# A change to a kernel

A Trainium2 kernel in raw Bass. Each change is traced through the code before it is run; then its result is given, and at the end why.

## The inputs

From the reference program:

~~~python
D_MODEL = 1024
BATCH = 1
SEQ = 128
DEPTH = 1
DEC_BATCH = 1
DEC_SEQ = 1024
PAST_LEN = 128
GRID_W = 64
H_A = 8
DK_A = 128
DV_A = 128
D_QK = H_A * DK_A
D_VA = H_A * DV_A
CHUNK = 64
CONV_K = 4
CONV_PAD_L = 2
D_B = 1024
NB_B = 8
BW_B = D_B // NB_B
LRU_C = 8.0
EPS = 1e-6
OFF_QKV = 2 * D_QK + D_VA
OFF_ZA = OFF_QKV + D_VA
OFF_XB = OFF_ZA + D_B
OFF_ZB = OFF_XB + D_B
IN_COLS = OFF_ZB + 4 * H_A
kernel_name = 'hybrid_gdn_rglru_prefix_diffusion_step'
~~~

The reference program's inputs, by name, type and shape:

~~~text
x_prompt: float32 [1, 128, 1024]
x_sample: float32 [1, 1024, 1024]
state_a_fwd: float32 [1, 1, 8, 128, 128]
state_a_bwd: float32 [1, 1, 8, 128, 128]
state_b_fwd: float32 [1, 1, 1024]
state_b_bwd: float32 [1, 1, 1024]
c: float32 [1, 1024]
c_ctx: float32 [1024]
norm_w: float32 [1, 1024]
w_mod: float32 [1, 1024, 3072]
b_mod: float32 [1, 3072]
w_in: float32 [1, 1024, 6176]
conv_a_w: float32 [1, 4, 3072]
conv_a_b: float32 [1, 3072]
a_log_fwd: float32 [1, 8]
dt_bias_fwd: float32 [1, 8]
a_log_bwd: float32 [1, 8]
dt_bias_bwd: float32 [1, 8]
onorm_a_w: float32 [1, 128]
conv_b_w: float32 [1, 4, 1024]
conv_b_b: float32 [1, 1024]
lru_wa_fwd: float32 [1, 8, 128, 128]
lru_ba_fwd: float32 [1, 1024]
lru_wx_fwd: float32 [1, 8, 128, 128]
lru_bx_fwd: float32 [1, 1024]
lru_lambda_fwd: float32 [1, 1024]
lru_wa_bwd: float32 [1, 8, 128, 128]
lru_ba_bwd: float32 [1, 1024]
lru_wx_bwd: float32 [1, 8, 128, 128]
lru_bx_bwd: float32 [1, 1024]
lru_lambda_bwd: float32 [1, 1024]
w_proj_a: float32 [1, 1024, 1024]
w_proj_b: float32 [1, 1024, 1024]
w_gate: float32 [1, 1024, 2048]
b_gate: float32 [1, 2048]
w_out: float32 [1, 1024, 1024]
final_norm_w: float32 [1024]
~~~

## The kernel

This version passes the check below. Parts that the changes do not touch are left out, as marked.

~~~python
from contextlib import ExitStack
import concourse.bass as bass
import numpy as np
from concourse import mybir
F32 = mybir.dt.float32
F32R = mybir.dt.float32r
ALU = mybir.AluOpType
ACT = mybir.ActivationFunctionType
AX = mybir.AxisListType
P = 128
D = 1024
KT = D // P
H = 8
CTX, LAT = 128, 1024
TOK = CTX + LAT
NT = TOK // P
TG = 3
NG = NT // TG
GW = TG * P
DIRS = 2
NI = NT * DIRS
# ... lines 22 to 26 left out
RAW = PAD_L + CTX + GAP + LAT + 1
CONV = RAW - GAP
# ... lines 29 to 31 left out
PA_CONV = 0
PA_NORM = 120
PB = 128
PB_LRU = PB
PB_GATE = PB + 88
# ... lines 37 to 39 left out
G_NEGCUM, G_BETA, G_EXPCUM, G_EXPREST, G_EXPALL = range(5)
GR_NEGCUM, GR_EXPCUM = range(2)
# ... lines 42 to 50 left out
class Resident:
    def __init__(self, nc, ctx):
        sb = lambda name, shape, dt=F32: ctx.enter_context(nc.sbuf_tensor(name, shape, dt))
        self.ident = sb("ident", [P, P + 1])
        self.par = sb("par", [P, 3 * P])
# ... lines 56 to 61 stand in the diff
        self.newb = sb("new_state_b_cols", [P, DIRS, H])
    def column(self, kind, h, d, t):
        return self.gates[:, kind, d, h, t:t + 1]
class Shared:
    def __init__(self, nc, ctx):
        sb = lambda name, shape, dt=F32: ctx.enter_context(nc.sbuf_tensor(name, shape, dt))
# ... lines 68 to 70 left out
        with nc.sbuf_tensor("o_w_hi4", [P, D], F32R) as self.hi4, nc.sbuf_tensor("o_w_lo4", [P, D], F32R) as self.lo4:
# ... lines 72 to 87 left out
def keep_busy(pe, out, ident, n):
    for _ in range(n):
        pe.matmul(out, ident, ident, start=True, stop=True)
# ... lines 91 to 100 left out
def gate_weights_in(sp, A, W, i):
    for k, name in enumerate(("lru_wa_fwd", "lru_wx_fwd", "lru_wa_bwd", "lru_wx_bwd")):
        sp.dma_start(W.gw[:, k, :], A[name][0, i]).then_inc(W.sems["gw_in"], 16)
def front_stage(nc, R, A, oa, rows, decay_rows, gate_rows, W):
    with ExitStack() as ctx:
# ... lines 106 to 110 left out
        B = 32
        Q = P // B
        BB = B * B
        wst, whi, wlo, dt = W.wst[:, 0], W.whi, W.wlo, W.dt
        R.gates = sb("gates", [P, 5, DIRS, H, NT])
        k2 = sb("d_k", [P, 2, CONV])
        q2 = sb("d_q", [P, CONV])
        v2 = sb("d_v", [P, CONV])
        row2 = sb("d_row2", [P, RAW])
        cb_ = sb("d_cb", [P, CONV])
        kn = sb("d_kn", [P, NT, P])
        vt = sb("d_vt", [P, NT, P])
        umat = sb("d_u", [P, NI, P])
        w1 = sb("d_w1", [P, NI, P])
        w2 = sb("d_w2", [P, NI, P])
        kq = sb("d_kq", [P, NI, P])
        with nc.sbuf_tensor("wg_hl", [P, KT, 8 * H], F32R) as wghl:
            pass
        wghi, wglo = wghl[:, :, 0:4 * H], wghl[:, :, 4 * H:8 * H]
        qg = sb("d_qg", [P, DIRS, NT, P])
# ... lines 131 to 137 stand in the diff
        tri, ones_, gfeat, dec_rows = (kqf[:, 0:512], kqf[:, 512:640], kqf[0:8 * H, 640:640 + TOK],
                                       kqf[0:HT, 640 + TOK:NI * P].rearrange("p (a c) -> p a c", a=4))
        qgf = qg[:, :, :, :].rearrange("p d t c -> p (d t c)")
        rows_in_ = qgf[:, 512:896].rearrange("p (a c) -> p a c", a=3)
        graw = qgf[:, 896:1184].rearrange("p (t n) -> p t n", t=NT)
        gam = qgf[:, 1184:1328].rearrange("p (d h t) -> p d h t", d=DIRS, h=H)
# ... lines 144 to 154 stand in the diff
        gain = sb("gain", [P, 2, KT])
        shift = sb("shift", [P, 2, KT])
        ss, ms, rstd = (sb(n, [P, NT]) for n in ("ss", "ms", "rstd"))
# ... lines 158 to 175 left out
        bank = [ctx.enter_context(nc.psum_tensor(f"db{i}", [P, 512], F32)) for i in range(8)]
# ... lines 177 to 185 left out
        vinv = lambda d, t: (w1, w2)[d][:, d * NT + t, :]
        einv = lambda d, t: (w2, w1)[d][:, d * NT + t, :]
        rc = (slice(0, 3 * B), slice(B, P))
        S = {n: sem("d_" + n) for n in (
            "w_in", "w_hi", "w_lo",  "proj_mm", "proj_out", "clear", "taps", "tap0", "silu", "sq_q", "ssq_mm", "ssq",
            "kt", "ssk", "kn", "ssk4", "nc", "root", "kk", "u", "bf", "bb", "bin", "uz", "x_set", "t1", "t2",
# ... lines 192 to 198 stand in the diff
        S["oa_store"], S["st_store"] = W.sems["oa_store"], W.sems["st_store"]
        w_in = A["w_in"][0].rearrange("(k p) n -> p k n", p=P)
        conv_a = A["conv_a_w"][0].rearrange("a (r p) -> (a r) p", p=P)
        row1 = lambda name: A[name][0].rearrange("(r p) -> r p", p=P)
        bcast = lambda name: A[name].broadcast_to([P, H])
        sources = [
            (0, 0, conv_a, 96), (0, 96, row1("conv_a_b"), 24), (0, 120, row1("norm_w"), KT),
            (1, 0, A["conv_b_w"][0].rearrange("a (r p) -> (a r) p", p=P), 32), (1, 32, row1("conv_b_b"), 8),
# ... lines 207 to 210 left out
            (2, 0, A["c_ctx"].rearrange("(r p) -> r p", p=P), 8), (2, 8, row1("c"), 8),
            (2, 16, A["state_b_fwd"][0, 0].rearrange("(r p) -> r p", p=P), 8),
            (2, 24, A["state_b_bwd"][0, 0].rearrange("(r p) -> r p", p=P), 8),
            (2, 32, row1("b_mod")[0:2 * KT, :], 2 * KT),
        ]
        small = [(dtb[:, 0, :], bcast("dt_bias_fwd")), (dtb[:, 1, :], bcast("dt_bias_bwd")),
# ... lines 217 to 222 stand in the diff
        PRE, PERW = 3, 4
        X1 = PRE + PERW * (H - 1) + 3
        STEPS = NT
        block_of = lambda h, c: PRE + PERW * h + (c if h < H - 1 or c < 2 else 2)
        column_of = [D, 0, 2 * D]
        for h_ in range(H):
            column_of += ([c * D + (h_ + 1) * P for c in QKV] if h_ < H - 1 else [4 * D, 5 * D]) + [3 * D + h_ * P]
        column_of.append(4 * D + P)
        def low_done(eng, j):
            h, c = divmod(j - PRE, PERW)
            if j == X1:
                eng.wait_ge(S["w_lo"], PRE + 2 * H + 1)
            elif j < PRE or c < 2 or j == 0:
                eng.wait_ge(S["w_lo"], j + 1 if j < PRE else PRE + 2 * h + c + 1)
            else:
                eng.wait_ge(S["w_lod"], 2 * h + c - 1)
        def proj_bank(gi):
            return bank[{NG: 1, NG + 1: 6, NG + 2: 7, 2 * NG: 0}.get(gi, 6 + gi % 2)]
        x_bank = lambda t, a: bank[6 - t % 2 * 2 + a]
# ... lines 242 to 249 left out
        def back_parts(level):
            return ((0, NT),) if level == 1 else ((0, 5), (5, NT))
# ... lines 252 to 258 stand in the diff
            return bank[(0, 1, 3)[n % NG]]
        def front_sync(sp):
            def load(j):
                if j:
                    low_done(sp, j - 1)
                sp.dma_start(wst[:, :, :], w_in[:, :, column_of[j]:column_of[j] + P]).then_inc(S["w_in"], 16)
            def decay_in(h):
                for d in range(DIRS):
                    src = decay_rows[GR_NEGCUM * DIRS + d, h * NT:(h + 1) * NT, :].rearrange("t p -> (t p)").unsqueeze(0)
                    sp.dma_start(dt[:, d * NT:(d + 1) * NT, :].rearrange("p t c -> p (t c)"),
                                 src.broadcast_to([P, NT * P])).then_inc(S["gr_in"], 16)
            def state_in(h):
                if h:
                    sp.wait_ge(S["ov"], h * STEPS * DIRS)
                for d, name in enumerate(("state_a_fwd", "state_a_bwd")):
                    sp.dma_start(state[:, d, :], A[name][0, 0, h]).then_inc(S["st_in"], 16)
            def store_branch(h):
                sp.wait_ge(S["fin"], (h + 1) * NF)
                sp.dma_start(oa[h * P:(h + 1) * P, :], cc).then_inc(S["oa_store"], 16)
# ... lines 278 to 308 stand in the diff
            for dst, src in consts:
                sp.dma_start(dst, src).then_inc(S["consts_in"], 16)
            load(2)
            load(3)
# ... lines 313 to 316 left out
            def gate_rows_in(ks):
                for k in ks:
                    if k == 0:
                        sp.wait_ge(S["taps"], 3 * H)
# ... lines 321 to 328 left out
            for h in range(H):
# ... lines 330 to 349 left out
                for d in (1, 0):
# ... lines 351 to 353 left out
                    src = decay_rows[GR_EXPCUM * DIRS + d, h * NT + 1:(h + 1) * NT, :].rearrange("t p -> (t p)")
                    sp.dma_start(qg[:, d, 1:NT, :].rearrange("p t c -> p (t c)"),
                                 src.unsqueeze(0).broadcast_to([P, LAT])).then_inc(S[f"eg_in{d}"], 16)
# ... lines 357 to 373 left out
                for d, name in enumerate(("new_af", "new_ab")):
                    sp.dma_start(A[name][0, 0, h], state0[:, d, :]).then_inc(S["st_store"], 16)
            low_done(sp, X1)
            sp.dma_start(W.wst[:, 0], w_in[:, :, 5 * D + P:5 * D + 2 * P]).then_inc(W.sems["w_in1"], 16)
            store_branch(H - 1)
            sp.wait_ge(S["gl_out"], 16)
        def front_gpsimd(pool):
            pool.memset(rows_in_, 0.0).then_inc(S["rows_zero"], 1)
# ... lines 382 to 384 left out
            for t in range(NT):
                pool.wait_ge(S["x_sq"], t + 1)
                pool.tensor_scalar(ms[:, t:t + 1], ss[:, t:t + 1], 1.0 / D, EPS, ALU.mult, ALU.add).then_inc(S["x_ms"], 1)
                pool.wait_ge(S["x_ms"], t + 1)
                pool.tensor_tensor(rstd[:, t:t + 1], ms[:, t:t + 1], half[:, 0, t:t + 1], ALU.pow
                                   ).then_inc(S["x_rstd"], 1)
# ... lines 391 to 394 left out
            def low(j):
                pool.wait_ge(S["w_hi"], j + 1)
                pool.tensor_tensor(wlo[:, j % 2], wst[:, :, :], whi[:, j % 2].bitcast(F32),
                                   ALU.subtract).then_inc(S["w_lo"], 1)
# ... lines 399 to 405 left out
            def set_identity(h):
# ... lines 407 to 411 left out
                pool.memset(xmat, 0.0).then_inc(S["x_set"], 1)
                pool.wait_ge(S["x_set"], 2 * h + 1)
# ... lines 414 to 426 stand in the diff
            select_decays(0)
            for h in range(H):
# ... lines 429 to 438 left out
                pool.wait_ge(S["bf"], (h + 1) * Q)
                pool.wait_ge(S["bb"], (h + 1) * Q)
# ... lines 441 to 445 left out
                pool.wait_ge(S["uz"], (h + 1) * Q)
# ... lines 447 to 471 left out
        def front_scalar(act):
            def high(j):
                act.wait_ge(S["w_in"], 16 * j + 16)
                if j >= 2:
                    act.wait_ge(S["proj_mm"], (j - 1) * NG)
                act.activation(whi[:, j % 2], wst[:, :, :], ACT.Copy).then_inc(S["w_hi"], 1)
            def evac(j, g, dst):
                gi = j * NG + g
                act.wait_ge(S["proj_mm"], gi + 1)
                for at, lo, hi in spans(g):
                    ins = act.activation(dst[:, at:at + hi - lo], proj_bank(gi)[:, lo:hi], ACT.Copy)
# ... lines 483 to 514 left out
            def first_tap(h, s):
                dst, c, src = (k2[:, h % 2, :], v2[:, :], q2[:, :])[s], QKV[s], row_of(h - 1, s)
                par = lambda a: R.par[:, PA_CONV + (a * 3 + c) * H + h:PA_CONV + (a * 3 + c) * H + h + 1]
# ... lines 518 to 525 left out
                act.activation(dst, src[:, 0:CONV], ACT.Identity, scale=par(0), bias=par(4)).then_inc(S["tap0"], 1)
            def silu(h, s):
                act.wait_ge(S["taps"], order(h, s) + 1)
                dst = (k2[:, h % 2, :], v2[:, :], q2[:, :])[s]
                act.activation(dst, dst, ACT.Silu).then_inc(S["silu"], 1)
            def silu_value(h, half):
                cs = (slice(0, HALF_ROW), slice(HALF_ROW, CONV))[half]
                act.wait_ge(S["taps"], order(h, 1) + 1)
                ins = act.activation(v2[:, cs], v2[:, cs], ACT.Silu)
                if half:
                    ins.then_inc(S["silu"], 1)
            def square_q(h):
                act.wait_ge(S["silu"], order(h, 2) + 1)
                act.activation(cb_[:, :], q2[:, :], ACT.Square).then_inc(S["sq_q"], 1)
# ... lines 540 to 544 left out
            def branch_sums(h):
# ... lines 546 to 548 left out
                for t in range(NT):
                    src = kacc[:, 0, :] if t == 0 else bank[(t - 1) // 4][:, (t - 1) % 4 * P:((t - 1) % 4 + 1) * P]
                    act.activation(cb_[:, t * P:(t + 1) * P], src, ACT.Square, accum_out=sso[:, t:t + 1]
                                   ).then_inc(S["osq"], 1)
            def branch_scale(h):
                act.wait_ge(S["ro"], h + 1)
                for t in range(NT):
                    src = kacc[:, 0, :] if t == 0 else bank[(t - 1) // 4][:, (t - 1) % 4 * P:((t - 1) % 4 + 1) * P]
                    act.activation(kacc[:, t, :], src, ACT.Copy, scale=ro[:, t:t + 1]).then_inc(S["kacc"], 1)
            def z_silu(h):
                act.wait_ge(S["proj_out"], (block_of(h, 3) + 1) * NG)
                z = row_of(h, 3)[:, PAD_L:PAD_L + CONV]
                act.activation(z, z, ACT.Silu).then_inc(S["z2"], 1)
            act.dma_start(R.ident[:, :], A["consts"][:, M_ID * P:(M_ID + 1) * P + 1]).then_inc(S["ident_in"], 16)
            act.wait_ge(S["c_done"], 1)
            act.activation(sct[:, :], craw[:, :, :].rearrange("p a k -> p (a k)"), ACT.Tanh, scale=0.5
                           ).then_inc(S["sil_c_t"], 1)
            def normalise(t):
# ... lines 567 to 597 stand in the diff
            act.wait_ge(S["clear"], 5)
            for g in range(NG):
                act.wait_ge(S["proj_mm"], g + 1)
                for at, lo, hi in spans(g):
                    ins = act.activation(row_of(-1, 0)[:, at:at + hi - lo], bank[2 + g][:, lo:hi], ACT.Copy)
                ins.then_inc(S["proj_out"], 1)
            high(2)
            evac(1, 0, row_of(-1, 2))
            act.wait_ge(S["gates_raw"], 1)
            act.activation(gu, gt, ACT.Exp, scale=-1.0).then_inc(S["act_exp"], 1)
            act.activation(ea[:, :, :], alog[:, :, :], ACT.Exp).then_inc(S["act_exp"], 1)
            act.wait_ge(S["gates_raw"], 2)
            act.activation(lu[:, :], lr[:, :], ACT.Exp, scale=-1.0).then_inc(S["act_exp"], 1)
# ... lines 611 to 613 left out
            for d in range(DIRS):
                act.activation(R.gates[:, G_BETA, d].rearrange("p h t -> p t h"),
                               graw[:, :, (2 * d + 1) * H:(2 * d + 2) * H], ACT.Tanh, scale=0.5).then_inc(S["act_th"], 1)
# ... lines 617 to 620 left out
            act.activation(flat(G_NEGCUM), bank[2][:, 0:NI * H], ACT.Copy, scale=-1.0).then_inc(S["cum_exp"], 1)
# ... lines 622 to 634 left out
            for h in range(H):
                last = h == H - 1
                for t in range(NT):
                    if t % TG == 0:
                        act.wait_ge(S["kt"], h * NG + t // TG + 1)
                    act.activation(kn[:, t, :], bank[2 + t // TG][:, t % TG * P:(t % TG + 1) * P], ACT.Square,
                                   accum_out=ssk[:, t:t + 1]).then_inc(S["ssk"], 1)
# ... lines 642 to 727 left out
                for s in range(STEPS):
# ... lines 729 to 738 left out
                    if s == 0:
                        for d in range(DIRS):
# ... lines 741 to 743 left out
                            act.activation(state0[:, d, :], bank[2 + 2 * d][:, P:2 * P], ACT.Copy).then_inc(S["st0"], 1)
                        act.wait_ge(S["ov"], (h * STEPS + 1) * DIRS)
                        act.activation(kacc[:, 0, :], bank[0][:, 0:P], ACT.Copy).then_inc(S["o0"], 1)
# ... lines 747 to 769 left out
        def front_tensor(pe):
            ident = R.ident[:, 0:P]
            ones = R.ident[:, P:P + 1]
            def project(j, g, ks=range(KT)):
# ... lines 774 to 779 left out
                ts = slice(g * GW, (g + 1) * GW)
# ... lines 781 to 785 left out
            def turned(out, src, g):
                for t in range(TG * g, TG * (g + 1)):
                    mm = pe.transpose(out[:, t % TG * P:(t % TG + 1) * P], src(t), ident)
# ... lines 789 to 791 left out
                    pe.wait_ge(S["kacc"], (h + 1) * NT)
                turned(out, lambda t: kacc[:, t, :], g).then_inc(S["ot"], 1)
# ... lines 794 to 847 stand in the diff
                    mm = pe.matmul(bank[2 + g][:, 0:GW], whi[:, 0, k, :], R.hlo[:, k, ts], start=False, stop=(k == KT - 1))
                    if k == KT - 1:
                        mm.then_inc(S["proj_mm"], 1)
                for g in range(NG):
# ... lines 852 to 857 stand in the diff
            for t in range(NT):
                mm = pe.transpose(gate_parts(t), gfeat[:, t * P:(t + 1) * P], R.ident[0:8 * H, 0:8 * H])
# ... lines 860 to 885 left out
            for h in range(H):
# ... lines 887 to 901 left out
                pe.wait_ge(S["kn"], h * NG + 1)
                gram(1, bank[2])
                pe.wait_ge(S["kn"], h * NG + 2)
                gram(2, bank[3])
                pe.wait_ge(S["kn"], h * NG + 3)
# ... lines 907 to 1065 left out
        def front_vector(dve):
# ... lines 1067 to 1071 left out
            def conv(h, s, taps):
# ... lines 1073 to 1075 left out
                for a in taps:
# ... lines 1077 to 1081 left out
                    else:
                        ins = dve.scalar_tensor_tensor(out=dst, in0=src[:, a:a + CONV], scalar=par(a),
# ... lines 1084 to 1088 left out
            def value_tap(h, a, half):
                par = R.par[:, PA_CONV + (a * 3 + QKV[1]) * H + h:PA_CONV + (a * 3 + QKV[1]) * H + h + 1]
# ... lines 1091 to 1095 left out
                ins = dve.scalar_tensor_tensor(out=v2[:, c0:c1], in0=row_of(h - 1, 1)[:, a + c0:a + c1], scalar=par,
# ... lines 1097 to 1099 left out
                elif half:
                    ins.then_inc(S["taps"], 1)
            def lru_tap(a):
                par = lambda at: R.par[:, PB_LRU + at * H:PB_LRU + at * H + 1]
                if a == 0:
                    dve.wait_ge(S["proj_out"], (block_of(H - 1, 0) + 1) * NG)
                    dve.wait_ge(S["kqt"], H * NG * DIRS)
                    ins = dve.tensor_scalar(W.xc, rows[:, 0, 0:CONV], par(0), par(4), ALU.mult, ALU.add)
                else:
                    dve.wait_ge(S["tap_x"], a)
                    ins = dve.scalar_tensor_tensor(out=W.xc, in0=rows[:, 0, a:a + CONV], scalar=par(a), in1=W.xc,
                                                   op0=ALU.mult, op1=ALU.add)
                ins.then_inc(S["tap_x" if a < TAPS - 1 else "xtaps"], 1)
# ... lines 1113 to 1117 left out
            def branch_out(h, g):
                dve.wait_ge(S["z2"], h + 1)
# ... lines 1120 to 1124 left out
            def low(j):
                dve.wait_ge(S["w_hi"], j + 1)
                dve.tensor_tensor(wlo[:, j % 2], wst[:, :, :], whi[:, j % 2].bitcast(F32),
                                  ALU.subtract).then_inc(S["w_lod"], 1)
            dve.wait_ge(S["c_t"], 1)
            dve.tensor_copy(craw[:, :, :].rearrange("p a k -> p (a k)"), bank[4][:, 0:2 * KT]).then_inc(S["c_done"], 1)
            dve.wait_ge(S["sil_c_t"], 1)
            dve.wait_ge(S["c_done"], 1)
# ... lines 1133 to 1136 left out
            xt = R.xt
            for t in range(NT):
                dve.wait_ge(S["x_t"], t + 1)
                for half_ in range(2):
                    ins = dve.tensor_copy(xt[:, 4 * half_:4 * half_ + 4, t * P:(t + 1) * P], v3(x_bank(t, half_)[:, :]))
                ins.then_inc(S["x_e"], 1)
            dve.wait_ge(S["rows_t"], 1)
            dve.tensor_copy(R.par[:, :], bank[4][:, 0:3 * P]).then_inc(S["par_done"], 1)
            dve.wait_ge(S["par_done"], 1)
            dve.tensor_scalar(R.par[:, PB + 40:PB + 72], R.par[:, PB + 40:PB + 72], 0.5, None, ALU.mult)
            dve.tensor_scalar(R.par[:, B_SCALE:B_SCALE + KT], R.par[:, B_SCALE:B_SCALE + KT], 1.0, None, ALU.add)
            link(dve.tensor_scalar(R.par[:, PB_GATE:PB_GATE + 16], R.par[:, PB_GATE:PB_GATE + 16], 0.5, None,
# ... lines 1149 to 1188 stand in the diff
            dve.tensor_copy(graw[:, 0:NT - 1, :], parts[:, :, 0:4 * H])
            link(dve.tensor_copy(graw[:, NT - 1, :], bank[5][:, 0:4 * H]))
            dve.tensor_tensor(graw[:, 0:NT - 1, :], graw[:, 0:NT - 1, :], parts[:, :, 4 * H:8 * H], ALU.add)
# ... lines 1192 to 1195 left out
            for d in range(DIRS):
                ins = dve.tensor_tensor(gx[:, :, d, :], graw[:, :, 2 * d * H:(2 * d + 1) * H],
# ... lines 1198 to 1221 left out
            for d in range(DIRS):
                ins = dve.tensor_tensor(gam[:, d], sp_[:, :, d, :].rearrange("p t h -> p h t"),
                                        ea[:, d, :].unsqueeze(2).broadcast_to([P, H, NT]), ALU.mult)
            ins.then_inc(S["gates_raw"], 1)
# ... lines 1226 to 1376 left out
def tail_stage(nc, R, A, oa, ob, gb, gate_rows, rows, W, F, x1_out):
    with ExitStack() as ctx:
# ... lines 1379 to 1385 left out
        with nc.sbuf_tensor("l_tg", [P, 4, CONV], F32) as tg:
# ... lines 1387 to 1390 left out
        with ExitStack() as early:
            eb = lambda name, shape, dt=F32R: early.enter_context(nc.sbuf_tensor(name, shape, dt))
# ... lines 1393 to 1395 left out
        with ExitStack() as early:
            eb = lambda name, shape: early.enter_context(nc.sbuf_tensor(name, shape, F32))
            a = eb("l_a", [P, DIRS, CONV])
            th = eb("l_th", [P, DIRS, CONV])
            z2 = eb("l_z2", [P, TOK])
# ... lines 1401 to 1407 left out
        ss = sb("o_ss", [P, 2])
# ... lines 1409 to 1412 left out
        bank = [ctx.enter_context(nc.psum_tensor(f"mb{i}", [P, 512], F32)) for i in range(8)]
# ... lines 1414 to 1420 left out
        HALF = D // 2
# ... lines 1422 to 1425 left out
        S = {n: sem("t_" + n) for n in (
            "mm", "xz_out", "gate", "gate_t", "fold", "nb", "scaled", "gb_out0", "gb_out1", "o_in0", "o_in1", "o_in2",
# ... lines 1428 to 1435 stand in the diff
            "tile": ("wg_lo", 1), "mix": ("g_mm", 1), "mix_hi": ("g_row", NG), "mix_lo": ("g_t", 1),
            "gate_in": ("c_in", 32), "half": ("g_copy", 1), "y_end": ("act_exp", 3), "ss_end": ("dve_w", 2),
            "fin_end": ("act_ln", 2), "store_end": ("consts_in", 32), "y": ("act_th", DIRS), "ss": ("gates_raw", 3),
# ... lines 1439 to 1443 left out
        w_in = A["w_in"][0].rearrange("(k p) n -> p k n", p=P)
# ... lines 1445 to 1488 left out
        par = lambda at, i: R.par[:, PB_LRU + at * H + i:PB_LRU + at * H + i + 1]
# ... lines 1490 to 1501 left out
            def load(j):
                if j >= 2:
                    sp.wait_ge(S["w_lo"], was["w_lo"] + j - 1)
                sp.dma_start(wst[:, slot(j), :, :], source(stream[j])).then_inc(S[f"w_in{j % 2}"], 16)
# ... lines 1506 to 1614 left out
                    pool.tensor_tensor(ss[:, c], ss_end[:, 0:1], ss_end[:, 1:2], ALU.add).then_inc(S["ss"], 1)
# ... lines 1616 to 1622 left out
            def high(item):
                j = place[item]
                act.wait_ge(S[f"w_in{j % 2}"], 16 * (j // 2 + 1))
                if item == 1:
                    act.wait_ge(S["x1_mm"], 1)
                elif 2 <= item < NB:
                    act.wait_ge(S["mm"], (item - 1) * NG)
                elif item == NB:
                    act.wait_ge(S["store"], was["store"] + 16 * H)
                    act.wait_ge(S["gb_out0"], 16 * KT // 2)
                    act.wait_ge(S["gb_out1"], 16 * KT // 2)
                elif item >= NB + KT - 2:
                    act.wait_ge(S["mm"], (item - KT + 1) * NG)
                act.activation(whi_of(item), wst[:, slot(j)], ACT.Copy).then_inc(S["w_hi"], 1)
# ... lines 1637 to 1870 left out
                dve.tensor_tensor(gwl[:, :, :], gw[:, :, :], gwh[:, :, :].bitcast(F32), ALU.subtract).then_inc(S["gw_lo"], 1)
# ... lines 1872 to 1992 left out
def build(nc, A):
# ... lines 1994 to 1996 left out
    decay_rows = nc.dram_tensor("decay_rows", (2 * DIRS, HT, P), F32, kind="Internal").ap()
    gate_rows = nc.dram_tensor("gate_rows", (2, D), F32, kind="Internal").ap()
    with ExitStack() as ctx:
        R = Resident(nc, ctx)
        rows = ctx.enter_context(nc.sbuf_tensor("padded_rows", [P, 2, RAW], F32))
        W = Shared(nc, ctx)
# ... lines 2003 to 2050 left out
~~~

## The check

Each version is built for the chip and then run in the instruction-level simulator with its race detector on. The run must end, and the outputs must be finite and agree with the reference within bounds. A version can fail by a data race, a semaphore race, a deadlock, NaN or inf, wrong values, a read of memory that it has not written, or a refusal by the build. The simulator fills memory that was never written with NaN and refuses most reads of bytes that still belong to an earlier tile. The race detector takes semaphore waits and drains, with what follows from them, as order. Queue order serves between TensorE's matmuls and transposes, except in the row-tile case below; on another engine it does not order a compute instruction's write after an earlier compute instruction's read, whatever the distance. It also counts as data races, when nothing orders them, two engines on one PSUM bank and 32-partition quadrant, reads included; two matmuls from different row tiles of one tiling mode into one bank and quadrant; and two Pool instructions in which different Q7 cores both read or both write the same 16 partitions, the cores being counted from each operand's start partition. A wait on an engine's compute instruction covers its earlier compute instructions. Most reads of SBUF or PSUM bytes last written under another tensor's name are refused, padding included.

## Change 1, to the kernel above

~~~diff
--- before.py
+++ after.py
@@ -56,6 +56,8 @@
         with nc.sbuf_tensor("xt", [P, KT, TOK], F32) as self.xt:
             pass
         self.hhi = sb("h_hi", [P, KT, TOK], F32R)
+        with nc.sbuf_tensor("x_rows", [P, NT, D], F32) as self.xin:
+            pass
         self.hlo = sb("h_lo", [P, KT, TOK], F32R)
         self.gates = None
         self.rate = sb("lru_rate", [P, 2, DIRS, H])
@@ -131,7 +133,6 @@
         flat_of = lambda v: v[:, :, :].rearrange("p t c -> p (t c)")
         hf = flat_of(umat).rearrange("p (a c) -> p a c", a=2)
         xsq = hf[:, 0, 0:D]
-        x = (flat_of(w1)[:, 0:D], flat_of(w1)[:, D:2 * D], flat_of(w2)[:, 0:D], flat_of(w2)[:, D:2 * D])
         xn = (flat_of(dt)[:, 0:D], flat_of(dt)[:, D:2 * D])
         kqf = flat_of(kq)
         wg = kqf[:, 640 + TOK:896 + TOK].rearrange("p (k n) -> p k n", k=KT)
@@ -144,11 +145,14 @@
         gx = qgf[:, 1328:1472].rearrange("p (t d h) -> p t d h", t=NT, d=DIRS)
         gu, gw, gl, gr, gt = (qgf[:, 1472 + 144 * i:1616 + 144 * i] for i in range(5))
         temp = W.wst[:, 1].rearrange("p k n -> p (k n)")
-        wmod = (flat_of(kn)[:, 0:D], flat_of(vt)[:, 0:D], temp[:, 0:D], cb_[:, 0:D])
+        wmod = (flat_of(w1)[:, 0:D], flat_of(w1)[:, D:2 * D], flat_of(w2)[:, 0:D], flat_of(w2)[:, D:2 * D],
+                flat_of(kn)[:, 0:D], flat_of(vt)[:, 0:D], temp[:, 0:D], cb_[:, 0:D],
+                q2[:, 0:D], k2[:, 0, 0:D], k2[:, 1, 0:D], v2[:, 0:D], kqf[:, 640:640 + D],
+                flat_of(kn)[:, 0:D], flat_of(vt)[:, 0:D], cb_[:, 0:D])
         wlast = (k2[:, 0, 0:D], v2[:, 0:D], cb_[:, 0:D])
         NL = len(wlast)
-        modrow = k2[0:2, :, :].rearrange("p a c -> p (a c)")
-        crow = v2[0:2 * KT, 0:P]
+        modrow = row2[:, 200:712].rearrange("p (a c) -> p a c", a=2)
+        crow = row2[0:2 * KT, 720:848]
         sc = sb("silu_c", [P, 2, KT])
         sct = sb("silu_c_tanh", [P, 2 * KT])
         craw = sb("c_cols", [P, 2, KT])
@@ -192,7 +196,7 @@
             "w1d", "w1p", "w2c", "w2p", "w_lod", "tz", "vt_mm", "vt", "kq_mm", "kqt", "mt", "mt_out", "it", "it_out", "eg_in0", "eg_in1",
             "qg", "gr_in", "dsel", "dexp", "st_in", "p1", "vnu", "p2", "vk", "vn", "p3", "st", "st0", "ov",
             "consts_in", "rows_in", "small_in", "rows_zero", "c_in", "c_t", "c_done", "sil_c_t", "silu_c", "ident_in", "wm0", "wm1",
-            "wm2", "wm3", "x0", "x1", "x2", "x3", "wg_in", "mod_row2", "rows_t", "par_done", "mod_k", "mod_row", "mod_t", "mod", "x_sq", "x_ms", "x_rstd", "x_n", "x_t",
+            "wm2", "wm3", "x0", "x1", "x2", "x3", "wg_in", "h_fa", "rows_t", "par_done", "mod_k", "mod_row", "mod_t", "mod", "x_sq", "x_ms", "x_rstd", "x_n", "x_t",
             "x_e", "wg_hi", "wg_lo", "h_f", "h_hi", "h_lo", "g_mm", "g_row", "g_t", "g_copy", "act_exp", "dve_w", "act_ln",
             "act_th", "gates_raw", "beta", "cum_mm", "cum_exp", "dec_t", "dec_copy", "dec_out", "gl_in0", "gl_in1", "gl_in2", "gl_mm",
             "gl_bias", "gl_row", "gl_out", "o0", "osq", "osum", "ro", "kacc", "z2", "ot", "fin", "own", "tap_x", "xtaps", "vtap", "it_dve", "w1c")}
@@ -217,6 +221,7 @@
                  (alog[:, 0, :], bcast("a_log_fwd")), (alog[:, 1, :], bcast("a_log_bwd"))]
         consts = [(tri, A["consts"][:, 0:M_ID * P]), (ones_, A["consts"][:, M_ONE * P:NM * P])]
         NW, NX = 4, 4
+        NOWN = 13
         B_SHIFT, B_SCALE = PC + 32, PC + 40
         order = lambda h, s: 3 * h + ((0, 2, 1)[s] if h == 0 else s)
         QKV = (1, 2, 0)
@@ -252,7 +257,9 @@
         def mod_rows(i):
             return slice(i * B, i * B + 2)
         def mod_bank(half_):
-            return bank[(5, 1)[half_]]
+            return bank[(2, 0)[half_]]
+        def rows_done(k, g=NG - 1):
+            return k + (NG - 1) * ((k + 3) // 4) + (g + 1 if k % 4 == 0 else 1)
         def gate_parts(t):
             return bank[0][:, t * 8 * H:(t + 1) * 8 * H] if t < NT - 1 else bank[5][:, 0:8 * H]
         def mt_bank(n):
@@ -278,31 +285,44 @@
             def x_load(t):
                 src = A["x_prompt"][0] if t == 0 else A["x_sample"][0, (t - 1) * P:t * P, :]
                 if t >= NX:
-                    sp.wait_ge(S["x_n"], t - NX + 1)
-                sp.dma_start(x[t % NX], src).then_inc(S[f"x{t % NX}"], 16)
+                    sp.wait_ge(S[f"x{t % NX}"], 16 * (t // NX))
+                sp.dma_start(R.xin[:, t, :], src).then_inc(S[f"x{t % NX}"], 16)
             def mod_load(n):
+                half_, k = divmod(n, KT)
                 if n >= NW:
-                    sp.wait_ge(S["mod_k"], n - NW + 1)
-                sp.dma_start(wmod[n % NW], A["w_mod"][0, n // 2 * P:(n // 2 + 1) * P, n % 2 * D:(n % 2 + 1) * D]
+                    sp.wait_ge(S[f"wm{n % NW}"], 16 * (n // NW))
+                if n >= NOWN:
+                    sp.wait_ge(S["mod_k"], KT)
+                src = A["w_mod"][0, k * P:(k + 1) * P, 0:2 * D].rearrange("p (a c) -> p a c", a=2)
+                sp.dma_start(wmod[n].rearrange("p (a c) -> p a c", a=2), src[:, :, half_ * 512:(half_ + 1) * 512]
                              ).then_inc(S[f"wm{n % NW}"], 16)
+            def small_rows_in(part):
+                for c, r, src, n in sources[part * 9:(part + 1) * 9]:
+                    sp.dma_start(rows_in_[r:r + n, c, :], src).then_inc(S["rows_in"], 16)
             for a, src in enumerate((A["c_ctx"], A["c"][0])):
                 sp.dma_start(crow[a * KT:(a + 1) * KT, :], src.rearrange("(k p) -> k p", p=P)).then_inc(S["c_in"], 16)
             x_load(0)
             x_load(1)
+            mod_load(0)
+            x_load(2)
+            x_load(3)
+            mod_load(1)
             sp.wait_ge(S["rows_zero"], 1)
-            for t in range(KT):
-                mod_load(2 * t)
-                mod_load(2 * t + 1)
-                for n in range(2 * t + 2, min(2 * t + 4, NT)):
-                    x_load(n)
-                if t in (1, 2):
-                    for c, r, src, n in sources[(t - 1) * 9:t * 9]:
-                        sp.dma_start(rows_in_[r:r + n, c, :], src).then_inc(S["rows_in"], 16)
-                elif t == 3:
-                    load(0)
-                elif t == 4:
-                    sp.dma_start(wg, A["w_in"][0, :, 6 * D:6 * D + 4 * H].rearrange("(k p) n -> p k n", p=P)
-                                 ).then_inc(S["wg_in"], 16)
+            small_rows_in(0)
+            x_load(4)
+            x_load(5)
+            mod_load(2)
+            small_rows_in(1)
+            x_load(6)
+            x_load(7)
+            mod_load(3)
+            x_load(8)
+            load(0)
+            mod_load(4)
+            sp.dma_start(wg, A["w_in"][0, :, 6 * D:6 * D + 4 * H].rearrange("(k p) n -> p k n", p=P)
+                         ).then_inc(S["wg_in"], 16)
+            for n in range(5, 2 * KT):
+                mod_load(n)
             load(1)
             for dst, src in small:
                 sp.dma_start(dst, src).then_inc(S["small_in"], 16)
@@ -414,13 +434,12 @@
                 pool.memset(xmat[:, 0:BB:B + 1], 1.0).then_inc(S["x_set"], 1)
             def clear_tail(h):
                 pool.memset(temp[:, 0:BB].rearrange("p (b n) -> p b n", n=B)[:, :, NI:B], 0.0).then_inc(S["tz"], 1)
-            low(0)
-            pool.wait_ge(S["x_t"], NT)
+            pool.wait_ge(S["mod_k"], 4)
             pool.memset(w1[:, :, :], 0.0).then_inc(S["clear"], 1)
             pool.memset(w2[:, :, :], 0.0).then_inc(S["clear"], 1)
-            pool.wait_ge(S["mod_k"], 2 * KT)
+            low(0)
+            pool.wait_ge(S["mod_k"], KT)
             clear_tail(0)
-            pool.wait_ge(S["h_lo"], 5)
             low(1)
             low(2)
             low(3)
@@ -567,31 +586,46 @@
                 act.wait_ge(S["x_rstd"], t + 1)
                 if t >= 2:
                     act.wait_ge(S["x_t"], t - 1)
-                act.activation(xn[t % 2], x[t % NX], ACT.Copy, scale=rstd[:, t:t + 1]).then_inc(S["x_n"], 1)
+                act.activation(xn[t % 2], R.xin[:, t, :], ACT.Copy, scale=rstd[:, t:t + 1]).then_inc(S["x_n"], 1)
             for t in range(NT):
                 act.wait_ge(S[f"x{t % NX}"], 16 * (t // NX + 1))
                 if t:
                     act.wait_ge(S["x_sq"], t)
-                act.activation(xsq, x[t % NX], ACT.Square, accum_out=ss[:, t:t + 1]).then_inc(S["x_sq"], 1)
+                act.activation(xsq, R.xin[:, t, :], ACT.Square, accum_out=ss[:, t:t + 1]).then_inc(S["x_sq"], 1)
                 if t:
                     normalise(t - 1)
             normalise(NT - 1)
             high(0)
             act.wait_ge(S["wg_in"], 16)
             act.activation(wghi, wg, ACT.Copy).then_inc(S["wg_hi"], 1)
-            act.wait_ge(S["mod_k"], 2 * KT)
-            for i in (2, 3):
-                act.activation(modrow[:, i * 512:(i + 1) * 512], bank[i][mod_rows(i), :], ACT.Copy).then_inc(S["mod_row2"], 1)
             act.wait_ge(S["x_sq"], NT)
-            for g in range(NG):
-                act.wait_ge(S["h_f"], g + 1)
-                act.activation(R.hhi[:, 0, g * GW:(g + 1) * GW], hf[:, 0, g * GW:(g + 1) * GW], ACT.Copy
-                               ).then_inc(S["h_hi"], 1)
-            for k in range(1, KT):
-                act.wait_ge(S["h_f"], NG + k)
-                act.activation(R.hhi[:, k, :], hf[:, k % 2, :], ACT.Copy).then_inc(S["h_hi"], 1)
-                if k == 1:
-                    high(1)
+            def high_rows(k):
+                if k % 4:
+                    act.wait_ge(S["h_f"], rows_done(k))
+                    act.activation(R.hhi[:, k, :], hf[:, k % 2, :], ACT.Copy).then_inc(S["h_hi"], 1)
+                    return
+                for g in range(NG):
+                    ts = slice(g * GW, (g + 1) * GW)
+                    act.wait_ge(S["h_f"], rows_done(k, g))
+                    act.activation(R.hhi[:, k, ts], hf[:, k % 2, ts], ACT.Copy).then_inc(S["h_hi"], 1)
+            def latent_rows(k):
+                if k >= 2:
+                    act.wait_ge(S["h_lo"], k - 1)
+                act.activation(hf[:, k % 2, CTX:TOK], R.xt[:, k, CTX:TOK], ACT.Identity, scale=gain[:, 1, k:k + 1],
+                               bias=shift[:, 1, k:k + 1]).then_inc(S["h_fa"], 1)
+            high_rows(0)
+            latent_rows(1)
+            act.wait_ge(S["h_fa"], 1)
+            high_rows(1)
+            high_rows(2)
+            high_rows(3)
+            high_rows(4)
+            latent_rows(5)
+            act.wait_ge(S["h_fa"], 2)
+            high_rows(5)
+            high_rows(6)
+            high(1)
+            high_rows(7)
             for g in range(NG):
                 act.wait_ge(S["g_mm"], 1)
                 act.activation(gfeat[:, g * GW:(g + 1) * GW], bank[5 + g][0:8 * H, 0:GW], ACT.Copy).then_inc(S["g_row"], 1)
@@ -794,54 +828,42 @@
             pe.wait_ge(S["ident_in"], 16)
             pe.wait_ge(S["c_in"], 32)
             pe.transpose(bank[4][:, 0:2 * KT], crow, R.ident[0:2 * KT, 0:2 * KT]).then_inc(S["c_t"], 1)
-            keep_busy(pe, bank[7][:, 0:P], ident, 9)
+            for half_ in range(2):
+                for j in range(2):
+                    keep_busy(pe, bank[half_][:, j * P:(j + 1) * P], ident, 2)
             pe.wait_ge(S["silu_c"], 1)
-            for t in range(KT):
-                for n in range(2 * t, 2 * t + 2):
-                    pe.wait_ge(S[f"wm{n % NW}"], 16 * (n // NW + 1))
-                    for m in range(2):
-                        i = n % 2 * 2 + m
-                        mm = pe.matmul(bank[i][mod_rows(i), :], sc[:, :, t], wmod[n % NW][:, m * 512:(m + 1) * 512],
-                                       start=(t == 0), stop=(t == KT - 1))
-                    mm.then_inc(S["mod_k"], 1)
-                if t == 6:
-                    pe.wait_ge(S["rows_in"], 16 * len(sources))
-                    pe.wait_ge(S["x_e"], NT - 1)
-                    pe.wait_ge(S["c_done"], 1)
-                    for j in range(3):
-                        mm = pe.transpose(bank[4][:, j * P:(j + 1) * P], rows_in_[:, j, :], ident)
-                    mm.then_inc(S["rows_t"], 1)
-                for n in range(2 * t, min(2 * t + 2, NT)):
-                    if n >= 2:
-                        pe.wait_ge(S["x_e"], n - 1)
-                    pe.wait_ge(S["x_n"], n + 1)
-                    for k in range(KT):
-                        mm = pe.transpose(x_bank(n, k // 4)[:, (k % 4) * P:(k % 4 + 1) * P],
-                                          xn[n % 2][:, k * P:(k + 1) * P], ident)
-                    mm.then_inc(S["x_t"], 1)
-            pe.wait_ge(S["par_done"], 1)
-            keep_busy(pe, bank[4][:, 3 * P:4 * P], ident, 4)
-            for half_ in range(2):
+            def idle(n):
+                keep_busy(pe, bank[3][:, 0:P], ident, n)
+            def modulate(n):
+                half_, k = divmod(n, KT)
+                pe.wait_ge(S[f"wm{n % NW}"], 16 * (n // NW + 1))
+                for i in range(Q):
+                    mm = pe.matmul(bank[half_][mod_rows(i), 0:256], sc[:, :, k], wmod[n][:, i * 256:(i + 1) * 256],
+                                   start=(k == 0), stop=(k == KT - 1))
+                mm.then_inc(S["mod_k"], 1)
+            def turn_x(n):
+                if n >= 2:
+                    pe.wait_ge(S["x_e"], n - 1)
+                pe.wait_ge(S["x_n"], n + 1)
+                for k in range(KT):
+                    mm = pe.transpose(x_bank(n, k // 4)[:, (k % 4) * P:(k % 4 + 1) * P],
+                                      xn[n % 2][:, k * P:(k + 1) * P], ident)
+                mm.then_inc(S["x_t"], 1)
+            def turn_columns(half_):
                 pe.wait_ge(S["mod_row"], half_ + 1)
-                pe.wait_ge(S["mod_row2"], half_ + 1)
-                for i in (*range(4 * half_, 4 * half_ + 4), *range(KT + 4 * half_, KT + 4 * half_ + 4)):
-                    mm = pe.transpose(mod_bank(half_)[:, 2 * i:2 * i + 2], modrow[:, i * P:(i + 1) * P], R.ident[0:2, 0:2])
+                for j in range(2):
+                    mm = pe.transpose(mod_bank(half_)[:, j * P:(j + 1) * P], modrow[:, half_, j * P:(j + 1) * P], ident)
                 mm.then_inc(S["mod_t"], 1)
-            keep_busy(pe, bank[0][:, 0:P], ident, 3)
-            pe.wait_ge(S["x_e"], NT)
-            pe.wait_ge(S["mod"], 2)
-            pe.wait_ge(S["par_done"], 1)
-            low_done(pe, 0)
-            pe.wait_ge(S["wg_lo"], 1)
-            for k in range(KT):
+            def first_high(k):
                 for g in range(NG):
-                    pe.wait_ge(S["h_hi"], g + 1 if k == 0 else NG + k)
+                    pe.wait_ge(S["h_hi"], rows_done(k, g))
                     ts = slice(g * GW, (g + 1) * GW)
                     pe.matmul(bank[2 + g][:, 0:GW], whi[:, 0, k, :], R.hhi[:, k, ts], start=(k == 0), stop=False)
                     pe.matmul(bank[2 + g][:, 0:GW], wlo[:, 0, k, :], R.hhi[:, k, ts], start=False, stop=False)
                 for g in range(NG):
                     ts = slice(g * GW, (g + 1) * GW)
                     pe.matmul(bank[5 + g][0:8 * H, 0:GW], wghl[:, k, :], R.hhi[:, k, ts], start=(k == 0), stop=False)
+            def first_low(k):
                 pe.wait_ge(S["h_lo"], k + 1)
                 for g in range(NG):
                     ts = slice(g * GW, (g + 1) * GW)
@@ -852,6 +874,64 @@
                     ts = slice(g * GW, (g + 1) * GW)
                     mm = pe.matmul(bank[5 + g][0:8 * H, 0:GW], wghl[:, k, :], R.hlo[:, k, ts], start=False,
                                    stop=(k == KT - 1))
+                return mm
+            modulate(0)
+            idle(4)
+            turn_x(0)
+            turn_x(1)
+            modulate(1)
+            idle(4)
+            turn_x(2)
+            turn_x(3)
+            idle(4)
+            modulate(2)
+            idle(4)
+            turn_x(4)
+            turn_x(5)
+            idle(4)
+            modulate(3)
+            idle(4)
+            turn_x(6)
+            turn_x(7)
+            modulate(4)
+            idle(4)
+            turn_x(8)
+            modulate(5)
+            idle(4)
+            pe.wait_ge(S["rows_in"], 16 * len(sources))
+            pe.wait_ge(S["x_e"], NT - 1)
+            pe.wait_ge(S["c_done"], 1)
+            for j in range(3):
+                mm = pe.transpose(bank[4][:, j * P:(j + 1) * P], rows_in_[:, j, :], ident)
+            mm.then_inc(S["rows_t"], 1)
+            modulate(6)
+            idle(6)
+            modulate(7)
+            idle(2)
+            turn_columns(0)
+            idle(4)
+            low_done(pe, 0)
+            pe.wait_ge(S["wg_lo"], 1)
+            first_high(0)
+            first_low(0)
+            modulate(8)
+            modulate(9)
+            modulate(10)
+            first_high(1)
+            first_low(1)
+            modulate(11)
+            modulate(12)
+            modulate(13)
+            first_high(2)
+            first_low(2)
+            modulate(14)
+            modulate(15)
+            first_high(3)
+            turn_columns(1)
+            first_low(3)
+            for k in range(4, KT):
+                first_high(k)
+                mm = first_low(k)
             mm.then_inc(S["g_mm"], 1)
             project(1, 0)
             pe.wait_ge(S["g_row"], NG)
@@ -1149,40 +1229,53 @@
                                    ALU.mult))
             dve.wait_ge(S["wg_hi"], 1)
             dve.tensor_tensor(wglo, wg, wghi.bitcast(F32), ALU.subtract).then_inc(S["wg_lo"], 1)
-            dve.wait_ge(S["mod_k"], 2 * KT)
-            for i in range(2):
-                dve.tensor_copy(modrow[:, i * 512:(i + 1) * 512], bank[i][mod_rows(i), :]).then_inc(S["mod_row"], 1)
             def gain_and_shift(half_):
                 k0, k1 = 4 * half_, 4 * half_ + 4
-                per_k = lambda v: v[:, :, k0:k1].rearrange("p a k -> p k a")
-                par_k = lambda at: R.par[:, at + k0:at + k1].unsqueeze(2).broadcast_to([P, 4, 2])
-                mod_of = lambda i: mod_bank(half_)[:, 2 * (KT * i + k0):2 * (KT * i + k1)].rearrange("p (k a) -> p k a", a=2)
+                dve.wait_ge(S["mod_k"], (half_ + 1) * KT)
+                dve.tensor_copy(modrow[:, half_, :], bank[half_][:, 0:256]).then_inc(S["mod_row"], 1)
+                per_k = lambda v: v[:, :, k0:k1].rearrange("p a (i j) -> p i j a", j=2)
+                par_k = lambda at: R.par[:, at + k0:at + k1].rearrange("p (i j) -> p i j", j=2).unsqueeze(3).broadcast_to(
+                    [P, 2, 2, 2])
+                turned_ = mod_bank(half_)[:, 0:256].rearrange("p (j i r) -> p i j r", j=2, r=B)
                 dve.wait_ge(S["mod_t"], half_ + 1)
-                dve.tensor_tensor(per_k(gain), mod_of(1), par_k(B_SCALE), ALU.add).then_inc(S["mod"], 1)
-                dve.tensor_tensor(per_k(shift), mod_of(0), par_k(B_SHIFT), ALU.add).then_inc(S["mod"], 1)
+                dve.tensor_tensor(per_k(gain), turned_[:, 2:4, :, 0:2], par_k(B_SCALE), ALU.add).then_inc(S["mod"], 1)
+                dve.tensor_tensor(per_k(shift), turned_[:, 0:2, :, 0:2], par_k(B_SHIFT), ALU.add).then_inc(S["mod"], 1)
                 dve.wait_ge(S["mod"], 2 * half_ + 2)
                 link(dve.tensor_tensor(per_k(gain), per_k(gain), par_k(PA_NORM), ALU.mult))
-            gain_and_shift(0)
-            dve.wait_ge(S["x_e"], NT)
-            dve.wait_ge(S["x_sq"], NT)
+            def context_rows(k):
+                if k >= 2:
+                    dve.wait_ge(S["h_lo"], k - 1)
+                return dve.tensor_scalar(hf[:, k % 2, 0:CTX], xt[:, k, 0:CTX], gain[:, 0, k:k + 1], shift[:, 0, k:k + 1],
+                                         ALU.mult, ALU.add)
+            def latent_rows(k, ts):
+                return dve.tensor_scalar(hf[:, k % 2, ts], xt[:, k, ts], gain[:, 1, k:k + 1], shift[:, 1, k:k + 1],
+                                         ALU.mult, ALU.add)
+            def rows_by_groups(k):
+                context_rows(k)
+                latent_rows(k, slice(CTX, GW)).then_inc(S["h_f"], 1)
+                for g in range(1, NG):
+                    latent_rows(k, slice(g * GW, (g + 1) * GW)).then_inc(S["h_f"], 1)
             def low_rows(k):
-                dve.wait_ge(S["h_hi"], NG + k)
+                dve.wait_ge(S["h_hi"], rows_done(k))
                 dve.tensor_tensor(R.hlo[:, k, :], hf[:, k % 2, :], R.hhi[:, k, :].bitcast(F32), ALU.subtract
                                   ).then_inc(S["h_lo"], 1)
-            for g in range(NG):
-                for a, ts in (((0, slice(0, CTX)), (1, slice(CTX, GW))) if g == 0 else ((1, slice(g * GW, (g + 1) * GW)),)):
-                    ins = dve.tensor_scalar(hf[:, 0, ts], xt[:, 0, ts], gain[:, a, 0:1], shift[:, a, 0:1], ALU.mult, ALU.add)
-                ins.then_inc(S["h_f"], 1)
-            gain_and_shift(1)
-            for k in range(1, KT):
-                if k >= 2:
-                    dve.wait_ge(S["h_lo"], k - 1)
-                for a, ts in ((0, slice(0, CTX)), (1, slice(CTX, TOK))):
-                    ins = dve.tensor_scalar(hf[:, k % 2, ts], xt[:, k, ts], gain[:, a, k:k + 1], shift[:, a, k:k + 1],
-                                            ALU.mult, ALU.add)
-                ins.then_inc(S["h_f"], 1)
-                low_rows(k - 1)
-            low_rows(KT - 1)
+            def whole_rows(k):
+                context_rows(k)
+                latent_rows(k, slice(CTX, TOK)).then_inc(S["h_f"], 1)
+            for half_ in range(2):
+                k = 4 * half_
+                gain_and_shift(half_)
+                if half_ == 0:
+                    dve.wait_ge(S["x_e"], NT)
+                    dve.wait_ge(S["x_sq"], NT)
+                rows_by_groups(k)
+                context_rows(k + 1).then_inc(S["h_f"], 1)
+                low_rows(k)
+                whole_rows(k + 2)
+                low_rows(k + 1)
+                whole_rows(k + 3)
+                low_rows(k + 2)
+                low_rows(k + 3)
             conv(0, 0, range(TAPS))
             dve.wait_ge(S["g_t"], 1)
             parts = bank[0][:, :].rearrange("p (t n) -> p t n", n=8 * H)
@@ -1428,8 +1521,8 @@
             "x_in0", "x_in1", "store0", "store1", "x1_mm", "gate_mm", "o_mm", "own", "fin")}
         reused = {
             "w_hi": ("x_sq", NT), "w_lo": ("x_ms", NT), "xc_hi": ("x_rstd", NT), "xc_lo": ("x_n", NT),
-            "gw_hi": ("x_t", NT), "gw_lo": ("x_e", NT), "taps": ("h_f", KT + 2), "z_t": ("h_hi", KT + 2),
-            "z2": ("h_lo", KT), "a": ("mod_k", 2 * KT), "th": ("mod_row", 2), "a2": ("mod_row2", 2),
+            "gw_hi": ("x_t", NT), "gw_lo": ("x_e", NT), "taps": ("h_f", KT + 4), "z_t": ("h_hi", KT + 4),
+            "z2": ("h_lo", KT), "a": ("mod_k", 2 * KT), "th": ("mod_row", 2), "a2": ("h_fa", 2),
             "m": ("mod_t", 2), "root": ("mod", 4), "p": ("rows_t", 1), "b": ("par_done", 1), "scan": ("c_t", 1),
             "states": ("c_done", 1), "out": ("sil_c_t", 1), "store": ("ident_in", 16), "nb_t": ("silu_c", 1),
             "nb_out": ("wg_in", 16), "gb_in": ("dec_out", 16), "o_hi": ("rows_zero", 1), "o_lo": ("wg_hi", 1),
~~~

### Trace

1. Hunks in order.
- Resident: `x_rows` [P, NT, D] is opened and closed before `hlo`.
- Views: `x` goes. `wmod` becomes 16 views. `modrow` and `crow` move from k2/v2 to `row2`.
- Semaphores: `mod_row2` goes, `h_fa` comes. `NOWN = 13`.
- `mod_bank` becomes banks 2 and 0. `rows_done` is new.
- SP: new load order and waits.
- Pool: `clear` memsets after `mod_k` 4, then `low(0)`; the `h_lo` 5 wait goes.
- ACT: reads `R.xin`; `high_rows` and `latent_rows` for k = 1 and 5.
- PE: `modulate`, `turn_x`, `turn_columns`, and projection interleaved with modulation.
- DVE: `gain_and_shift` per half, new row helpers.
- Tail: `reused` counts.

2. Does `x_rows` fit, and is it dead when `hlo` is written? Its size is 9·1024·4 = 36864 bytes per partition; `hlo` is 8·1152·4 = 36864, so nothing grows. The last xin reader is ACT's `normalise(8)`, giving x_n 9, then PE x_t 9. DVE waits x_t 9 before its last `x_e` copy and then `x_e` NT and `x_sq` NT before any row work, so `low_rows(0)` writes `hlo` afterwards. Each `hlo` row is written under its own name before `h_lo` k+1 lets PE read it.

3. x loads: x0 takes t = 0, 4, 8. `x_load(4)` waits x0 ≥ 16 and `x_load(8)` waits 32, so two DMAs never share a count in flight. No slot is reused.

4. Weight loads. wm0 takes n = 0, 4, 8, 12: waits 16, 32, 48, with PE waiting 16·(n//4+1). The final value is 64, as before. Reuse: n = 13, 14, 15 go to kn, vt, cb_, which held n = 4, 5, 7. `mod_k` ≥ 8 means modulate(0..7) have completed. n = 12 is kqf 640:1664, clear of tri/ones (0:640) and of wg (1792:2048). It overlaps `gfeat`, but ACT writes that after `g_mm`, later on PE than modulate(12). q2, k2, v2 hold n = 8..11; DVE's first conv follows its `mod_k` 16 wait.

5. Do the Pool memsets of w1/w2 hit live weights? They hold n = 0..3, and `pool.wait_ge(S["mod_k"], 4)` precedes both. `clear_tail(0)` writes `temp`, holding n = 6, after `mod_k` 8. The dropped `h_lo` 5 wait guarded no visible byte: `low(1)` writes wlo slot 1 and reads wst after `w_hi` 2. Nothing is exposed.

6. Is the whole-partition copy `bank[half_][:, 0:256]` reading unwritten PSUM? modulate writes only partitions 32i and 32i+1. But `keep_busy(pe, bank[half_][:, j * P:(j + 1) * P], ident, 2)` with j = 0, 1 writes all 128 partitions of columns 0:256 in banks 0 and 1 beforehand. `start` at k = 0 clears bits, not data, per the Trainium skill's PSUM page. The four outputs of one modulate lie in four quadrants, so no start clears another's sum. The stray rows are finite and land in unread transposed columns.

7. Index check. `wmod[n]` columns are shift 512 then scale 512 of the half. Slice i of 256 and chunk j of 128 give i = 0, 1 shift, i = 2, 3 scale, local k = 2(i%2)+j. The transpose puts row 32i+a at column 128j+32i+a. `"p (j i r) -> p i j r"` with r = 32 reads exactly that, and `[:, 2:4, :, 0:2]` is scale with a = 0, 1. gain uses `(i j)` for k, matching. Three free dimensions fit the 3-D patterns of tensor_tensor. Shapes are all [P, 2, 2, 2].

8. Bank reuse. `turn_columns(0)` writes bank 2, which DVE reads. `first_high(0)` restarts bank 2 after `h_hi` 1, which follows `h_f` 1, after those reads. Bank 4 (par rows) was read by DVE before the same point; banks 5 to 7 likewise through `x_e` NT. Idle matmuls use bank 3, which has no reader yet. `turn_columns(1)` writes bank 0 after `mod_row` 2, so the bank 0 copy is finished. Bank 1 is read before `mod_row` 2, and PE's `project(1, 0)` comes later. Bank 0's second DVE reads precede `h_f` 7, hence `first_high(4)`, hence gate_parts.

9. row2: modrow is 200:712, crow 720:848, disjoint. crow is DMA-written, waited by `c_in` 32. The first evacuations wait `proj_mm`, whose first increment is at k = 7, after turn_columns(1) on PE. The pad clears are in left-out lines.

10. Counts. DVE order for `h_f`: row 0 gives 1, 2, 3; context(1) 4; rows 2, 3 give 5, 6; row 4 gives 7, 8, 9; rows 5, 6, 7 give 10, 11, 12. `rows_done`: k=0 gives 1..3; k=1: 1+2+1 = 4; k=3: 3+2+1 = 6; k=4: 4+2+g+1 = 7..9; k=5: 5+4+1 = 10; k=7: 12. ACT's `h_hi` follows the same sequence. The tail bases KT+4 = 12 and `h_fa` 2 agree. `mod_row` 2, `mod` 4, `mod_t` 2 and `mod_k` 16 also hold.

11. Can ACT's latent rows race? `latent_rows(1)` reads gain, shift, xt after `high_rows(0)` waited `h_f` 3, which covers DVE's gain multiply. hf slot 1 is fresh. It then waits `h_fa` 1 before `high_rows(1)` reads hf and overwrites xt row 1 as hhi; `h_f` 4 covers DVE's context read. `latent_rows(5)` waits `h_lo` 4. That means low_rows(3) ended, itself after `h_hi` 6, so ACT's own read of hf slot 1 is ordered too. Its gain comes from half 1, covered by `h_f` 9. DVE low_rows(1) waits `h_hi` 4, after ACT's write. context_rows(5) waits `h_lo` 4. whole_rows(2), (3) wait 1 and 2; rows_by_groups(4) waits 3. Every slot reuse is held.

12. Cycle check. DVE in half 0 needs only `h_hi` up to 6, which needs `h_f` up to 6. whole_rows(2) is issued before low_rows(1), so ACT's row 2 wait is met. PE reaches modulate(15) needing only `h_hi` 5 and `h_lo` 3. DVE then meets `mod_k` 16 and gives `mod_row` 2; PE's first_high(3) needs `h_hi` 6, given in half 0. SP's mod_load(13) needs modulate(7), and the loads that PE needs before that are issued earlier. Pool's low(0) needs modulate(3) and high(0); load(0) precedes mod_load(4). high(1) needs load(1), which needs w_lo 1 and the weight loads, while PE's early projection does not need it. No cycle.

13. No printed fault stands. The riskiest new access is ACT writing hf slot 1 and overlaying xt row 5 beside DVE; `act.wait_ge(S["h_lo"], k - 1)` with the `h_fa` and `h_f` waits closes it. What remains is risk in left-out lines, chiefly pad clears of row2 and the wlast loads. The forecast is a pass.

Verdict before the run: it passes the check (chance of passing: 86 in 100).

### Result

The version passed the check. It also gave the right result on a Trainium2 chip.

## Why change 1 passed

A near version failed with a data race:

~~~text
RaceCondition: Single-core race (core 0)
WRITE(d_v) without proper synchronization with prior op READ(d_v) which is PE instruction #1, but this WRITE is only synchronized with PE instructions through #0. The current op is SDMA packets on HWDGE queue of SP (qSPDynamicHW) engines 0,1,2,3,4,5,6,7,8,9,10,11,12,13,14,15 (#42 on engine 0).
Prior Instruction I-4220 :  PE Matmult wait:S[d_c_in]>=32 out=[dt.float32@db4_set:[[512, 128], [1, 16]]] in=[dt.float32@ident_set:[[129, 16], [1, 16]], dt.float32@d_v_set:[[1155, 16], [1, 128]]] start_tensor_calc=True stop_tensor_calc=True is_transpose=True tile_size=(32, 128) tile_position=(0, 0)  update:S[d_c_t]++1
[cut]
~~~

From that version to this one:

~~~diff
--- before.py
+++ after.py
@@ -153,5 +153,5 @@
         NL = len(wlast)
         modrow = row2[:, 200:712].rearrange("p (a c) -> p a c", a=2)
-        crow = v2[0:2 * KT, 0:P]
+        crow = row2[0:2 * KT, 720:848]
         sc = sb("silu_c", [P, 2, KT])
         sct = sb("silu_c_tanh", [P, 2 * KT])
~~~

The place that could break most easily is the 16-row input to the first transpose. It sits beside weight loads that now have their own buffers and few waits. `mod_load(11)` writes `v2[:, 0:D]`. Since 11 is below `NOWN = 13`, SP waits only for `wm3` ≥ 32, a count of earlier DMAs that says nothing about PE.

In the near version `crow = v2[0:2 * KT, 0:P]`, so PE's `pe.transpose(bank[4][:, 0:2 * KT], crow, ...)` reads bytes that this load overwrites. The message names that pair: a prior PE Matmult with `is_transpose=True`, waiting for `d_c_in` ≥ 32 and reading `d_v` on 16 partitions by 128 columns, against a DMA write on SP's queue synchronized with PE instructions only through #0, while the Matmult is #1.

That the write is load 11 is likely: the message does not name the load, but `v2` stands once in `wmod`.

Here `crow = row2[0:2 * KT, 720:848]`. No weight view lies in `row2`, and `modrow` takes 200:712. In the kernel before the change `crow` was also in `v2`, but none of the four `wmod` buffers was.

The deciding rule, an unordered write after a read, comes from the message and the stated check.

The trace in hindsight. The forecast was right. Steps 4 and 9 decide it together: step 4 puts n = 8..11 in q2, k2, v2, and step 9 puts `crow` in row2 at 720:848, disjoint from `modrow`. Neither says that load 11 has no wait on PE, so the danger that the move avoids is closed without being named; step 13 picks the ACT rows as riskiest instead. The `h_f` counts to 12, the four `wm` waits and the 36864-byte overlay recount correctly. Step 9 on the pad clears and step 4 on the first writers of q2, k2 and v2 rested partly on left-out lines. The result settles the doubts in step 13 about the row2 clears and the `wlast` loads.

To carry over. When loads get their own buffers and drop their wait on the consumer, list every earlier reader of those bytes, including small scratch views of another use, and find a wait that orders each read before the load; a count of earlier DMAs that says nothing about the reader, as `wm3` ≥ 32 says nothing about PE, does not.
